# Reordering of the first FFN up-projection unit: operand order, weight-split timing, and the engine and order of the T-matrix preparation

A Trainium2 kernel in raw Bass, reviewed for correctness before it was run.

## The reference

~~~python
import jax, jax.numpy as jnp
from jax import lax
import numpy as np
D_MODEL = 1024
BATCH = 1
SEQ = 1024
DEPTH = 1
CHUNK = 64
RNN_WIDTH = 1024
RNN_HEADS = 8
RNN_HEAD_DIM = RNN_WIDTH // RNN_HEADS
CONV_WIDTH = 4
LRU_C = 8.0
SGU_WIDTH = 1024
SGU_GROUPS = 8
SGU_GROUP_DIM = SGU_WIDTH // SGU_GROUPS
SGU_BLOCK = 2 * CHUNK
D_FF = 3 * D_MODEL
FFN_CONV_WIDTH = 3
N_BRANCHES = 2
N_MOD = 6
EPS = 1e-6
IN_COLS = 2 * RNN_WIDTH + 2 * SGU_WIDTH + N_BRANCHES * D_MODEL
kernel_name = "hybrid_rglru_sgu_convffn_block"
def _rmsnorm(x, g):
    x32 = x.astype(jnp.float32)
    y = x32 * lax.rsqrt(jnp.mean(x32 * x32, axis=-1, keepdims=True) + EPS)
    return (y * g.astype(jnp.float32)).astype(x.dtype)
def _layernorm(x, g, b):
    x32 = x.astype(jnp.float32)
    mu = jnp.mean(x32, axis=-1, keepdims=True)
    var = jnp.mean(jnp.square(x32 - mu), axis=-1, keepdims=True)
    y = (x32 - mu) * lax.rsqrt(var + EPS)
    return (y * g.astype(jnp.float32) + b.astype(jnp.float32)).astype(x.dtype)
def _modulated_norm(x, g, shift, scale):
    return _rmsnorm(x, g) * (1.0 + scale[:, None, :]) + shift[:, None, :]
def _causal_dwconv(x, w, b):
    k_width = w.shape[0]
    seq = x.shape[1]
    xp = jnp.pad(x, ((0, 0), (k_width - 1, 0), (0, 0)))
    y = b + xp[:, 0:seq, :] * w[0]
    for k in range(1, k_width):
        y = y + xp[:, k:k + seq, :] * w[k]
    return y
def _block_diag(x, w, b):
    bsz, seq, _ = x.shape
    xh = x.reshape(bsz, seq, RNN_HEADS, RNN_HEAD_DIM)
    y = jnp.einsum("bshi,hij->bshj", xh, w)
    return y.reshape(bsz, seq, RNN_WIDTH) + b
def _lin_combine(left, right):
    a_l, u_l = left
    a_r, u_r = right
    return a_l * a_r, a_r * u_l + u_r
def _rg_lru(x, w_a, b_a, w_x, b_x, lam):
    r = jax.nn.sigmoid(_block_diag(x, w_a, b_a).astype(jnp.float32))
    i = jax.nn.sigmoid(_block_diag(x, w_x, b_x).astype(jnp.float32))
    log_a = LRU_C * r * jax.nn.log_sigmoid(lam.astype(jnp.float32))
    a = jnp.exp(log_a)
    mult = jnp.sqrt(-jnp.expm1(2.0 * log_a))
    u = mult * (i * x.astype(jnp.float32))
    _, h = lax.associative_scan(_lin_combine, (a, u), axis=1)
    return h.astype(x.dtype)
def _spatial_gating(u, v, ln_g, ln_b, w_s, b_s):
    bsz, seq, _ = v.shape
    n_blk = seq // SGU_BLOCK
    v = _layernorm(v, ln_g, ln_b)
    vb = v.reshape(bsz, n_blk, SGU_BLOCK, SGU_GROUPS, SGU_GROUP_DIM)
    mask = jnp.tril(jnp.ones((SGU_BLOCK, SGU_BLOCK), dtype=w_s.dtype))
    mixed = jnp.einsum("gts,bnsgd->bntgd", w_s * mask, vb)
    mixed = mixed + jnp.transpose(b_s)[None, None, :, :, None]
    return u * mixed.reshape(bsz, seq, SGU_WIDTH)
def setup_inputs(seed: int = 0) -> dict:
    key = jax.random.key(seed)
    ks = jax.random.split(key, 26)
    def nrm(k, shape, scale):
        return jax.random.normal(k, shape, jnp.float32) * scale
    a_c = jax.random.uniform(ks[12], (DEPTH, RNN_WIDTH), jnp.float32, 0.9, 0.999)
    s = a_c ** (1.0 / LRU_C)
    lru_lambda = jnp.log(s) - jnp.log1p(-s)
    return {
        "x": nrm(ks[0], (BATCH, SEQ, D_MODEL), 1.0),
        "c": nrm(ks[1], (BATCH, D_MODEL), 1.0),
        "w_ada": nrm(ks[2], (DEPTH, D_MODEL, N_MOD * D_MODEL), D_MODEL ** -0.5),
        "b_ada": nrm(ks[3], (DEPTH, N_MOD * D_MODEL), 0.02),
        "norm_mix_g": 1.0 + nrm(ks[4], (DEPTH, D_MODEL), 0.05),
        "w_in": nrm(ks[5], (DEPTH, D_MODEL, IN_COLS), D_MODEL ** -0.5),
        "rnn_conv_w": nrm(ks[6], (DEPTH, CONV_WIDTH, RNN_WIDTH), CONV_WIDTH ** -0.5),
        "rnn_conv_b": nrm(ks[7], (DEPTH, RNN_WIDTH), 0.02),
        "lru_w_a": nrm(ks[8], (DEPTH, RNN_HEADS, RNN_HEAD_DIM, RNN_HEAD_DIM), RNN_HEAD_DIM ** -0.5),
        "lru_b_a": nrm(ks[9], (DEPTH, RNN_WIDTH), 0.02),
        "lru_w_x": nrm(ks[10], (DEPTH, RNN_HEADS, RNN_HEAD_DIM, RNN_HEAD_DIM), RNN_HEAD_DIM ** -0.5),
        "lru_b_x": nrm(ks[11], (DEPTH, RNN_WIDTH), 0.02),
        "lru_lambda": lru_lambda,
        "sgu_ln_g": 1.0 + nrm(ks[13], (DEPTH, SGU_WIDTH), 0.05),
        "sgu_ln_b": nrm(ks[14], (DEPTH, SGU_WIDTH), 0.02),
        "sgu_w_s": nrm(ks[15], (DEPTH, SGU_GROUPS, SGU_BLOCK, SGU_BLOCK), SGU_BLOCK ** -0.5),
        "sgu_b_s": 1.0 + nrm(ks[16], (DEPTH, SGU_GROUPS, SGU_BLOCK), 0.1),
        "w_branch_a": nrm(ks[17], (DEPTH, RNN_WIDTH, D_MODEL), RNN_WIDTH ** -0.5),
        "w_branch_b": nrm(ks[18], (DEPTH, SGU_WIDTH, D_MODEL), SGU_WIDTH ** -0.5),
        "w_out": nrm(ks[19], (DEPTH, D_MODEL, D_MODEL), D_MODEL ** -0.5),
        "norm_ffn_g": 1.0 + nrm(ks[20], (DEPTH, D_MODEL), 0.05),
        "w_up": nrm(ks[21], (DEPTH, D_MODEL, 2 * D_FF), D_MODEL ** -0.5),
        "ffn_conv_w": nrm(ks[22], (DEPTH, FFN_CONV_WIDTH, 2 * D_FF), FFN_CONV_WIDTH ** -0.5),
        "ffn_conv_b": nrm(ks[23], (DEPTH, 2 * D_FF), 0.02),
        "w_down": nrm(ks[24], (DEPTH, D_FF, D_MODEL), D_FF ** -0.5),
        "norm_final_g": 1.0 + nrm(ks[25], (D_MODEL,), 0.05),
    }
def reference(x, c, w_ada, b_ada, norm_mix_g, w_in, rnn_conv_w, rnn_conv_b,
              lru_w_a, lru_b_a, lru_w_x, lru_b_x, lru_lambda,
              sgu_ln_g, sgu_ln_b, sgu_w_s, sgu_b_s,
              w_branch_a, w_branch_b, w_out,
              norm_ffn_g, w_up, ffn_conv_w, ffn_conv_b, w_down, norm_final_g):
    split_idx = [RNN_WIDTH, 2 * RNN_WIDTH, 2 * RNN_WIDTH + SGU_WIDTH,
                 2 * RNN_WIDTH + 2 * SGU_WIDTH, 2 * RNN_WIDTH + 2 * SGU_WIDTH + D_MODEL]
    c_act = jax.nn.silu(c)
    for l in range(DEPTH):
        mod = c_act @ w_ada[l] + b_ada[l]
        shift1, scale1, gate1, shift2, scale2, gate2 = jnp.split(mod, N_MOD, axis=-1)
        h = _modulated_norm(x, norm_mix_g[l], shift1, scale1)
        z = h @ w_in[l]
        xr, gr, zu, zv, ga, gb = jnp.split(z, split_idx, axis=-1)
        xr = _causal_dwconv(xr, rnn_conv_w[l], rnn_conv_b[l])
        y_a = _rg_lru(xr, lru_w_a[l], lru_b_a[l], lru_w_x[l], lru_b_x[l], lru_lambda[l])
        y_a = (y_a * jax.nn.gelu(gr)) @ w_branch_a[l]
        y_b = _spatial_gating(jax.nn.gelu(zu), jax.nn.gelu(zv), sgu_ln_g[l], sgu_ln_b[l],
                              sgu_w_s[l], sgu_b_s[l])
        y_b = y_b @ w_branch_b[l]
        merged = jax.nn.sigmoid(ga) * y_a + jax.nn.sigmoid(gb) * y_b
        x = x + gate1[:, None, :] * (merged @ w_out[l])
        h = _modulated_norm(x, norm_ffn_g[l], shift2, scale2)
        hid = _causal_dwconv(h @ w_up[l], ffn_conv_w[l], ffn_conv_b[l])
        act, val = jnp.split(hid, 2, axis=-1)
        x = x + gate2[:, None, :] * ((jax.nn.gelu(act) * val) @ w_down[l])
    return _rmsnorm(x, norm_final_g)
_drawn_inputs = setup_inputs
def setup_inputs(seed=0):
    import zlib
    import numpy as np
    out = dict(_drawn_inputs(seed))
    spreads = {}
    factors = {'lru_b_a': 38.301,
     'lru_b_x': 8.0,
     'sgu_ln_g': 6.996,
     'sgu_ln_b': 28.588,
     'ffn_conv_b': 6.072,
     'rnn_conv_b': 3.577,
     'sgu_b_s': 3.564,
     'norm_ffn_g': 2.725}
    for name, (base, spread) in spreads.items():
        noise = np.random.default_rng([zlib.crc32(name.encode()), seed]).standard_normal(out[name].shape)
        drawn = base * np.exp(spread * noise) if base else spread * noise
        out[name] = __import__('jax').numpy.asarray(drawn.astype(out[name].dtype))
    for name, factor in factors.items():
        out[name] = (out[name] * factor).astype(out[name].dtype)
    return out
~~~

## The kernel before

This version passed the check below.

Parts that the change does not touch are left out, as marked.

~~~python
from contextlib import ExitStack
import concourse.bass as bass
from concourse import mybir
F32 = mybir.dt.float32
F32R = mybir.dt.float32r
ALU = mybir.AluOpType
ACT = mybir.ActivationFunctionType
AX = mybir.AxisListType.X
P = 128
HALF = 512
EPS = 1e-6
LRU_C = 8.0
def build(nc, a, out):
    _, S, D = a["x"].shape
    KT = D // P
    NB = S // P
    G = a["sgu_w_s"].shape[1]
    FT = a["w_down"].shape[1] // P
    NG = FT // KT
    assert S == 2 * HALF and KT == 8 and G == KT and FT % KT == 0 and a["lru_w_a"].shape[2] == P
    CW = a["rnn_conv_w"].shape[1]
    FW = a["ffn_conv_w"].shape[1]
    ROWS = [
# ... lines 24 to 54 left out
    with ExitStack() as ctx:
        def sem(name):
            return ctx.enter_context(nc.semaphore(name))
        BASE = (nc.sbuf_base + 31) // 32 * 32
        KB = 1024
        TILE = 4 * S
        OFF = {}
# ... lines 62 to 70 left out
        QUAD = 8 * HALF * 4
        KH = KT // 2
        HALF_OP = KH * P * 4
# ... lines 74 to 124 left out
        HID_AT = [("H", 3 * QUAD), ("H", 3 * QUAD + QUAD // 2), ("T", TILE), ("H", 0)]
# ... lines 126 to 156 left out
        la4n = const("la4n", [KT])
        lt = const("lt", [6, KT])
        rs = const("rs", [KT])
        stats = const("stats", [2, 6])
        mv = const("mv", [2])
        sd = const("sd", [1])
        ss = const("ss", [KT])
        eps_t = const("eps_t", [1])
        rsd = const("rsd", [1])
        dsh1 = const("dsh1", [KH])
        dsh = const("dsh", [KH])
        assert coff[0] <= 4 * KB + 512, coff[0]
        def C(name, i=0, n=1):
            c0 = col[name] + i
            return pc[:, c0:c0 + n]
        N2_LAST, N2_ROOT = 2, 6
        XSLOT = (1, 2, 3)
        SCALE_AT = (0, 3, 6, 7, 8)
        COPIER = (1, 1, 0, 1, 1, 1, 0, 1)
        ps = [ctx.enter_context(nc.psum_tensor(f"ps{i}", [P, 2, HALF], F32)) for i in range(4)]
        def flat(t):
            return t[:, :, :].rearrange("p h t -> p (h t)")
        def blocks(t):
            return t[:, :, :].rearrange("p h (b t) -> p (h b) t", t=P)
        consts_made, eps_made, param_T, param_col = sem("consts_made"), sem("eps_made"), sem("param_T"), sem("param_col")
        x_landed = [sem(f"x_landed{i}") for i in range(4)]
        rows_landed = [sem(f"rows_landed{i}") for i in range(2)]
        scale_landed = [sem(f"scale_landed{i}") for i in range(KT // 2)]
        shift_landed = [[sem(f"shift_landed{h}_{i}") for i in range(KT // 2)] for h in range(2)]
        xT_psum, xT_copied = sem("xT_psum"), [sem("xT_copied_act"), sem("xT_copied_dve")]
        x_squared, x_root, x_diag, x_rbc = sem("x_squared"), sem("x_root"), sem("x_diag"), sem("x_rbc")
# ... lines 188 to 226 left out
        H = [slice(h * HALF, (h + 1) * HALF) for h in range(2)]
        HB = NB // 2
        SEQ = [("G", 0), ("G", 1)] + [("R", m) for m in range(KT)] + [("ZV", i) for i in range(4)]
        SEQ += [("G", g) for g in range(2, KT)] + [(kind, i) for kind in ("ZU", "A", "B", "O") for i in range(4)]
        NF = len(SEQ)
        SEQ += [("U", 0), ("U", 1)]
        for u in range(2, FT - 3):
            SEQ.append(("U", u))
            if u % 2 == 0:
                SEQ.append(("D", (u - 2) // 2))
        SEQ += [("U", FT - 3), ("U", FT - 2), ("U", FT - 1), ("D", FT // 2 - 2), ("D", FT // 2 - 1)]
        PLAIN = 2
        LASTD = FT // 2 - 1
        AT = {item: pos for pos, item in enumerate(SEQ)}
        BANKS = [(ps[2], ps[1]), (ps[0], ps[3])]
        V_BLOCK = {AT["G", 2 + b] if b < 6 else AT["ZU", b - 6]: b for b in range(NB)}
        ADA_AT = {AT["A", 1]: 0, AT["A", 2]: 1, AT["B", 0]: 2, AT["B", 1]: 3}
        def plain(item):
            return item[0] in "ABO" or item == ("G", 0) or item[0] == "U" and item[1] < PLAIN
        def left_of(item):
            if item[0] == "D":
                return [f"D{i}" for i in range(4)]
            if item == ("G", 0):
                return ("A11", "A21", "A12", "A22")
            return ("A11", "A12", "A21", "A22") if plain(item) else ("A11", "S1", "S2", "S4", "S3", "A12", "A22")
        first_op, n_ops, used_at, slot_of, loads, s_slots, block_unit = {}, 0, {}, [], {}, {}, {}
        n_used, n_loaded, n_s = 0, [0] * 6, 0
        spare = [(i, None) for i in range(6)]
        for item in SEQ:
            first_op[item] = n_ops
            names, own, loads[item] = left_of(item), {}, []
            for name in ("A11", "A21", "A22", "A12") if len(names) == 7 else names:
                slot, freed_by = spare.pop(0)
                n_loaded[slot] += 1
                own[name] = (slot, raw_land[slot], 16 * n_loaded[slot])
                loads[item].append((name, slot, freed_by))
            if len(names) == 7:
                slot, freed_by = spare.pop(0)
# ... lines 265 to 281 left out
        NO = first_op["O", 0]
        NU = first_op["U", 0]
# ... lines 284 to 298 left out
        x_keep = nc.dram_tensor("x_keep", (P, KT, S), F32, kind="Internal").ap()
        ya_keep = nc.dram_tensor("ya_keep", (P, KT, S), F32, kind="Internal").ap()
        gate_keep = nc.dram_tensor("gate_keep", (P, 2 * KT, S), F32, kind="Internal").ap()
        block = ctx.enter_context(nc.Block())
        @block.sync
        def _(sp):
# ... lines 305 to 350 left out
            def ada_pieces(e, start, stop):
                ring = ada_ring[e // 2]
                for k in range(start, stop):
# ... lines 354 to 357 left out
                    elif e == 2:
                        sp.wait_ge(*used_at[first_op["B", 0] - 1])
                    else:
                        sp.wait_ge(ring_used, KT * e)
# ... lines 362 to 382 left out
            for pos in range(2, NF):
# ... lines 384 to 417 left out
                if SEQ[now] == ("ZU", 3):
                    sp.wait_ge(*used_at[first_op["ZU", 3]])
                    sp.dma_start(ya_raw[1][:, :, :], ya_keep[:, KH:KT, :]).then_inc(ya_landed[1], 16)
                if SEQ[now] == ("B", 3):
# ... lines 422 to 435 left out
        def _(pool):
            nc.gpsimd.memset(ident[:, :], 0.0).then_inc(consts_made, 1)
            pool.wait_ge(consts_made, 1)
            nc.gpsimd.affine_select(out=ident[:, :], in_=ident[:, :], compare_op=ALU.not_equal, fill=1.0, base=0,
                                    pattern=[[-1, P]], channel_multiplier=1).then_inc(consts_made, 1)
            nc.gpsimd.memset(ones[:, :], 1.0).then_inc(consts_made, 1)
            def weight_sums(item, parts=(0, 1)):
                n0, at = first_op[item], s_slots[item]
                made = 4 * block_unit[item]
                a11, a21, a22, a12 = (raw[at[x][0]][:, :, :] for x in ("A11", "A21", "A22", "A12"))
                s1 = raw[at["S1"][0]][:, :, :]
                if 0 in parts:
                    if at["S1"][1] is not None:
                        pool.wait_ge(f_lo, at["S1"][1] + 1)
                    pool.wait_ge(at["A21"][1], at["A21"][2])
                    pool.wait_ge(at["A22"][1], at["A22"][2])
                    nc.gpsimd.tensor_tensor(s1, a21, a22, ALU.add).then_inc(s_made, 1)
                    pool.wait_ge(at["A11"][1], at["A11"][2])
                    pool.wait_ge(s_made, made + 1)
                    nc.gpsimd.tensor_tensor(a21, a11, a21, ALU.subtract).then_inc(s_made, 1)
                if 1 in parts:
                    pool.wait_ge(f_lo, n0 + 1)
                    pool.wait_ge(s_made, made + 2)
                    nc.gpsimd.tensor_tensor(a11, s1, a11, ALU.subtract).then_inc(s_made, 1)
                    pool.wait_ge(f_lo, n0 + 2)
                    pool.wait_ge(at["A12"][1], at["A12"][2])
                    pool.wait_ge(s_made, made + 3)
                    nc.gpsimd.tensor_tensor(s1, a12, a11, ALU.subtract).then_inc(s_made, 1)
            pool.wait_ge(tn_ready, KH)
            pool.wait_ge(scale_psum, 1)
            nc.gpsimd.tensor_tensor(t1w[:, :, :], tn[:, 0:KH, H[1]], tn[:, 0:KH, H[0]], ALU.subtract).then_inc(u_made, 1)
            weight_sums(SEQ[1], (0,))
            pool.wait_ge(tn_ready, KT)
            pool.wait_ge(u_made, 1)
            pool.wait_ge(spilled, 16)
            nc.gpsimd.tensor_tensor(u2w[:, :, :], tn[:, KH:KT, H[1]], t1w[:, :, :], ALU.subtract).then_inc(u_made, 1)
            nc.gpsimd.tensor_tensor(t3w[:, :, :], tn[:, KH:KT, H[1]], tn[:, 0:KH, H[1]], ALU.subtract).then_inc(u_made, 1)
            weight_sums(SEQ[1], (1,))
            pool.wait_ge(u_made, 2)
            nc.gpsimd.tensor_tensor(u4w[:, :, :], tn[:, KH:KT, H[0]], u2w[:, :, :], ALU.subtract).then_inc(u_made, 1)
            for pos in range(2, AT["A", 0]):
                weight_sums(SEQ[pos])
                m = prev_unit(pos, "R", 2)
                if m is not None:
                    pool.wait_ge(scanned, m + 1)
                    nc.gpsimd.tensor_tensor(ti[m % 2][:, :], ti[m % 2][:, :], gg[m % 2][:, :], ALU.mult).then_inc(y_ready, 1)
                if SEQ[pos] == ("ZV", 0):
                    pool.wait_ge(ws_landed, 16)
                    nc.gpsimd.affine_select(out=ws_raw[:, :, :], in_=ws_raw[:, :, :], compare_op=ALU.is_ge, fill=0.0, base=0,
                                            pattern=[[0, G], [-1, P]], channel_multiplier=1).then_inc(ws_masked, 1)
            pool.wait_ge(t2_made, KH)
            pool.wait_ge(norm_lo, 3 * KT)
            nc.gpsimd.tensor_tensor(t4w[:, :, :], b21[:, 0, :, :].bitcast(F32), t2w[:, :, :], ALU.subtract).then_inc(t4_made, 1)
            pool.wait_ge(t4_made, 1)
            nc.gpsimd.tensor_tensor(t4w[:, :, :], t4w[:, :, :], b21[:, 1, :, :].bitcast(F32), ALU.add).then_inc(t4_made, 1)
            for u in range(PLAIN, FT):
                weight_sums(("U", u))
            for i in range(2 * KT):
                h = i // KT
                pool.wait_ge(sqf_ready, i + 1)
                if i % KT == 0:
                    pool.wait_ge(t_lo, 4)
                    nc.gpsimd.tensor_copy(qf[:, H[h]], sqf[i % 4][:, :]).then_inc(qf_added, 1)
                else:
                    pool.wait_ge(qf_added, i)
                    nc.gpsimd.tensor_tensor(qf[:, H[h]], qf[:, H[h]], sqf[i % 4][:, :], ALU.add).then_inc(qf_added, 1)
        @block.tensor
        def _(pe):
            PRODUCTS = ((0, 0), (0, 1), (1, 0))
            def token_sums(psum, h, q=q):
                for j in range(HB):
                    last = nc.tensor.matmul(psum[:, j:j + 1], q[:, h * HALF + j * P:h * HALF + (j + 1) * P],
                                            ones[:, 0:1], start=True, stop=True)
                last.then_inc(ss_ready, 1)
            def norm_scale(h):
                pe.wait_ge(diag_ready, h + 1)
                nc.tensor.matmul(ps[3][:, h, :], ones[:, :],
# ... lines 513 to 536 left out
            pe.wait_ge(cact_ready, 1)
            def column_sums(acc, n, psum):
                for j in range(n):
                    last = nc.tensor.matmul(psum[:, j:j + 1], acc[:, j * P:(j + 1) * P], ones[:, 0:1], start=True, stop=True)
# ... lines 541 to 555 left out
            def set_free(pos, tile):
# ... lines 557 to 569 left out
                if tile == 0 and e is not None:
                    pe.wait_ge(mod_ready, e + 1)
            def three(bank, left, lk, right, rk, first, last, onto=False):
                for w, x in PRODUCTS:
                    done = nc.tensor.matmul(bank, left[:, w, lk, :], right[:, x, rk, :],
                                            start=(first and w == 0 and x == 0), stop=(last and w == 1),
                                            skip_group_check=onto)
                return done
            def product7(bank, n, right, onto=False):
                ready(n)
                for k in range(KH):
                    done = three(bank, wop[n % 4], k, right, k, not onto and k == 0, k == KH - 1, onto)
                done.then_inc(used, 1)
            def unit(pos, t_sem=None, between=None):
                act_t, val_t = BANKS[pos % 2]
# ... lines 585 to 612 left out
                product7(val_t[:, 0, :], n0 + 6, t4q, True)
            def plain_unit(banks, n0, right, free, k_sem=None):
                for s, psum in enumerate(banks):
                    free(s)
# ... lines 617 to 628 left out
            BLOCKS = ((b11, b12), (b21, b22))
            def normed(k, x, h):
                return BLOCKS[k // KH][h][:, x, k % KH, :]
            def first_gates():
                for e in range(2):
                    pe.wait_ge(xT_copied[e], COPIER.count(e))
                for k in range(KT):
                    pe.wait_ge(norm_lo, k + 1)
                    for s, psum in enumerate(BANKS[0]):
                        n = 2 * (k // KH) + s
# ... lines 639 to 644 left out
                        if k % KH == KH - 1:
                            done.then_inc(used, 1)
                    if k == 2:
                        pe.wait_ge(s1_ready, 1)
# ... lines 649 to 722 left out
            def proj_free(i):
                def free(s):
                    if i == 0:
                        pe.wait_ge(mb_done, KT - 1 - s)
                    else:
                        pe.wait_ge(x2_ready, 2 * i + s - 1)
                return free
            for i in range(3):
                plain_unit([ps[0], ps[1]], first_op["O", i], merged, proj_free(i), mg_lo if i == 0 else None)
            def proj_half(s, h, middle=None):
                for k in range(KT):
# ... lines 734 to 741 left out
                    if h == 1 and k % KH == KH - 1:
                        done.then_inc(used, 1)
                if h == 0:
                    done.then_inc(half_done, 1)
            for s in range(2):
                pe.wait_ge(x2_ready, KT - 3 + s)
                proj_half(s, 0)
            def first_sums():
                pe.wait_ge(mb_done, KT)
                pe.wait_ge(q2_half, 2)
                token_sums(ps[3][:, 1, :], 0)
            def second_sums():
                pe.wait_ge(ss_root, 1)
                pe.wait_ge(q2_added, KT)
                token_sums(ps[3][:, 1, :], 1)
            proj_half(0, 1, first_sums)
            norm_scale(0)
            proj_half(1, 1)
            def second_unit(pos):
                pe.wait_ge(norm_lo, 3 * KT)
                pe.wait_ge(x2_ready, KT)
                plain_unit(BANKS[pos % 2], first_op[SEQ[pos]], normed, lambda s: None)
            def first_unit():
                left = (b11, b21)
                for s, psum in enumerate(BANKS[0]):
                    if s:
                        norm_scale(1)
                        pe.wait_ge(x2_ready, KT)
                    for k in range(KT):
                        n = NU + 2 * s + k // KH
                        pe.wait_ge(norm_lo, KT + k + 1)
                        if k % KH == 0:
                            ready(n)
                        if s == 0 and k == KH:
                            second_sums()
                        three(psum[:, 0, :], wop[n % 4], k % KH, left[k // KH], k % KH, k == 0, k == KT - 1)
                turns = [(k, s) for k in range(KH) for s in range(2)]
                turns += [(k, s) for s in range(2) for k in range(KH, KT)]
                right = (b12, b22)
                for k, s in turns:
                    if s == 0:
                        pe.wait_ge(norm_lo, 2 * KT + k + 1)
                    done = three(BANKS[0][s][:, 1, :], wop[(NU + 2 * s + k // KH) % 4], k % KH, right[k // KH], k % KH,
                                 k == 0, k == KT - 1)
                    if (k, s) in ((KH - 1, 0), (KT - 1, 0), (KT - 2, 1), (KT - 1, 1)):
                        done.then_inc(used, 1)
            def down(j, pos):
                n0 = first_op["D", j]
                for m in range(KT):
                    psum = BANKS[pos % 2][m % 2]
                    if m < 2:
                        set_free(pos, m)
                    else:
                        pe.wait_ge(down_used, KT * j + m - 1)
                    for kk in range(2):
                        n = n0 + 2 * (m // 4) + kk
                        ready(n)
                        pe.wait_ge(hid_lo, 2 * j + kk + 1)
                        x_of = hid[hid_slot(2 * j + kk)]
                        for w, x in ((0, 0), (0, 1), (1, 0)):
                            for h in range(2):
                                done = nc.tensor.matmul(psum[:, h, :], wop[n % 4][:, w, m % 4, :], x_of[:, x, H[h]],
                                                        start=(kk == 0 and w == 0 and x == 0), stop=(kk == 1 and w == 1))
                    done.then_inc(tile_done, 1)
            first_unit()
            for pos in range(NF, len(SEQ) - 1):
# ... lines 808 to 815 left out
            def last_down(i):
# ... lines 817 to 823 left out
                for kk in range(2):
# ... lines 825 to 828 left out
                    for w, x in ((0, 0), (0, 1), (1, 0)):
                        done = nc.tensor.matmul(quarter[i % 4], wop[n % 4][:, w, m % 4, :], x_of[:, x, H[h]],
                                                start=(kk == 0 and w == 0 and x == 0), stop=(kk == 1 and w == 1))
                done.then_inc(tile_done, 1)
            def out_block(i, upto=KT, start=0):
                psum = BANKS[0][i % 2]
# ... lines 835 to 865 left out
        def _(act):
            epsc = eps_t[:, 0:1]
            def hi(n):
                slot, landed, count = slot_of[n]
                act.wait_ge(landed, count)
                if n >= 4:
                    act.wait_ge(*used_at[n - 4])
                nc.scalar.activation(wop[n % 4][:, 0, :, :], raw[slot][:, :, :], ACT.Copy).then_inc(f_hi, 1)
            def snap(pos, i):
                act_t, val_t = BANKS[pos % 2]
                base = 3 * block_unit[SEQ[pos]]
                u2 = snap_u2r if pos <= AT["ZV", 0] else snap_u2
                dst, src = ((snap_p1, val_t[:, 0, :]), (snap_p5, act_t[:, 1, :]), (u2, val_t[:, 0, :]))[i]
                act.wait_ge(*used_at[first_op[SEQ[pos]] + i])
                if base:
                    act.wait_ge(joined, base - (0, 1, 2)[i])
# ... lines 882 to 1051 left out
            def ya_high(k):
                act.wait_ge(ya_landed[k // KH], 16)
                if k < 6:
                    act.wait_ge(*used_at[first_op["ZU", 3] + (1, 2, 4)[k // 2]])
                else:
                    act.wait_ge(ya_lo, KH)
                nc.scalar.activation(ya_split[:, k, 0, :], ya_raw[k // KH][:, k % KH, :], ACT.Copy).then_inc(ya_hi, 1)
            def yb_high(k):
                act.wait_ge(yb_ready, k + 1)
                if k < 6:
                    act.wait_ge(*used_at[first_op["A", 0] - 1])
                else:
                    act.wait_ge(ya_lo, KT)
                nc.scalar.activation(yb_split[k][:, 0, :], vv[:, k, :], ACT.Copy).then_inc(yb_hi, 1)
            OUT = {"G": gate_tanh, "ZV": v_gelu, "ZU": u_gelu}
# ... lines 1067 to 1142 left out
            def proj(m):
                act.wait_ge(x2_ready, m + 1)
                if m:
                    act.wait_ge(q2_added, m)
                nc.scalar.activation(sq[:, :], xT[:, m, :], ACT.Square).then_inc(sq2_ready, 1)
                hi(NO + 2 * m + 4)
                hi(NO + 2 * m + 5)
            def square(m, h, read, added, done):
                act.wait_ge(read, added)
                nc.scalar.activation(sq[:, H[h]], xT[:, m, H[h]], ACT.Square).then_inc(done, 1)
            def token_root(h, psum, count):
                act.wait_ge(ss_ready, count)
                nc.scalar.activation(rs[:, HB * h:HB * h + HB], psum[:, 0:HB], ACT.Sqrt, bias=epsc, scale=1.0 / D)\
# ... lines 1156 to 1160 left out
            root_table()
            act.wait_ge(x2_half, 1)
            square(KT - 2, 0, q2_added, KT - 2, sq2_half)
            act.wait_ge(x2_half, 2)
            square(KT - 1, 0, q2_half, 1, sq2_half)
            token_root(0, ps[3][:, 1, :], 1)
            act.wait_ge(x2_ready, KT - 1)
            square(KT - 2, 1, q2_added, KT - 2, sq2_ready)
            hi(NU)
            hi(NU + 1)
            for n in range(2 * KT):
                h, k = divmod(n, KT)
                act.wait_ge(nt_ready, n + 1)
                if h == 0:
                    scaled, piece = nt_half[n % 4], (b11, b21)[k // KH]
                else:
                    scaled, piece = (n12, n22)[k // KH][:, k % KH, :], (b12, b22)[k // KH]
                nc.scalar.activation(piece[:, 0, k % KH, :], scaled, ACT.Identity,
                                     bias=mod[:, 3 * KT + k:3 * KT + k + 1]).then_inc(norm_hi, 1)
                if n == N2_LAST:
                    act.wait_ge(x2_ready, KT)
                    square(KT - 1, 1, q2_added, KT - 1, sq2_ready)
                if n == N2_ROOT:
                    token_root(1, ps[3][:, 1, :], 2)
                    hi(NU + 2)
                    hi(NU + 3)
            def tap(u, s, pos):
                n0, slot = first_op["U", u], hid_slot(u)
                if u < PLAIN:
                    act.wait_ge(*used_at[n0 + 2 * s + 1])
                else:
                    tile_done_at(pos, s)
                if s == 0 and u >= 3 and u < FT - 1:
                    act.wait_ge(tile_done, KT * ((u - 3) // 2 + 1))
                if s == 0 and u == 2:
                    act.wait_ge(t_lo, 4)
                f = u + s * FT
                nc.scalar.activation(hidw[slot][:, 1 - s, :], flat(BANKS[pos % 2][s]), ACT.Identity, bias=C("ffn_conv_b", f),
                                     scale=C("ffn_conv_w2", f)).then_inc(tap0b if s else tap0a, 1)
            def gelu(u):
                ca = hidw[hid_slot(u)][:, 1, :]
                act.wait_ge(ca_ready, u + 1)
                nc.scalar.activation(ca, ca, ACT.Gelu_apprx_tanh).then_inc(ga_ready, 1)
            def hid_high(u):
                slot = hid_slot(u)
                act.wait_ge(g_ready, u + 1)
                nc.scalar.activation(hid[slot][:, 0, :], hidw[slot][:, 1, :], ACT.Copy).then_inc(hid_hi, 1)
            def t_high(i):
                dst, src = ((t1q, t1w), (t2q, t2w), (t3q, t3w), (t4q, t4w))[i]
                if i == 0:
                    act.wait_ge(t1_made, 1)
                elif i == 3:
                    act.wait_ge(t4_made, 2)
                    act.wait_ge(*used_at[first_op["U", 1] + 3])
                else:
                    act.wait_ge(t2_made, KH)
                    act.wait_ge(t3_made, KH)
                nc.scalar.activation(dst[:, 0, :, :], src[:, :, :], ACT.Copy).then_inc(t_hi, 1)
            hi(NU + 4)
            hi(NU + 5)
            tap(0, 0, NF)
            hi(NU + 6)
            hi(NU + 7)
            t_high(0)
            tap(0, 1, NF)
            hi(NU + 8)
            gelu(0)
            t_high(1)
            hi(NU + 9)
            t_high(2)
            hid_high(0)
            hi(NU + 10)
            tap(1, 0, NF + 1)
            before = 1
            for pos in range(NF, len(SEQ) - 1):
                kind, u = SEQ[pos]
                n0 = first_op[kind, u]
                if kind == "U" and u >= PLAIN:
                    for w in range(7):
                        if w in (1, 2, 3):
                            snap(pos, w - 1)
                        if w == 0 and before is not None:
                            tap(before, 1, pos - 1)
# ... lines 1244 to 1302 left out
        def _(dve):
            V = nc.vector
# ... lines 1305 to 1311 left out
            def lo(n):
                dve.wait_ge(f_hi, n + 1)
                V.tensor_tensor(wop[n % 4][:, 1, :, :], raw[slot_of[n][0]][:, :, :], wop[n % 4][:, 0, :, :].bitcast(F32),
                                ALU.subtract).then_inc(f_lo, 1)
            def join(pos, i):
                act_t, val_t = BANKS[pos % 2]
                n0, base = first_op[SEQ[pos]], 3 * block_unit[SEQ[pos]]
                u2 = snap_u2r if pos <= AT["ZV", 0] else snap_u2
                out_b, in_b, kept, left, taken = (
                    (act_t[:, 1, :], act_t[:, 1, :], u2, n0 + 3, 3),
                    (val_t[:, 1, :], val_t[:, 0, :], snap_p5, n0 + 4, 2),
                    (act_t[:, 0, :], act_t[:, 0, :], snap_p1, n0 + 5, 1))[i]
                dve.wait_ge(*used_at[left])
                dve.wait_ge(snapped, base + taken)
                V.tensor_tensor(out_b, in_b, kept[:, :], ALU.add).then_inc(joined, 1)
# ... lines 1327 to 1330 left out
            TERMS = 9
            V.memset(eps_t[:, :], EPS).then_inc(eps_made, 1)
            for i in range(NB):
# ... lines 1334 to 1336 left out
                if i == 3:
# ... lines 1338 to 1341 left out
                    V.tensor_tensor(lt[:, 0, :], lt[:, 2, :], lam, ALU.max).then_inc(lam_e, 1)
            def mod_piece(acc, w, k, done=None):
                if k == 0:
                    ins = V.tensor_scalar(acc[:, :], w, cact[:, 0:1], None, ALU.mult)
                else:
                    ins = V.scalar_tensor_tensor(acc[:, :], w, cact[:, k:k + 1], acc[:, :], ALU.mult, ALU.add)
                if done is not None:
                    ins.then_inc(done, 1)
                else:
                    step(ins)
# ... lines 1352 to 1581 left out
            def gate_a(m):
                n0 = first_op["A", m // 2]
                dve.wait_ge(*used_at[n0 + 2 * (m % 2) + 1])
                dve.wait_ge(tg_back[m % 2], 16 * (m // 2 + 1))
                dve.wait_ge(yb_lo, m + 1)
                V.scalar_tensor_tensor(xT[:, m, :], tg[m % 2][:, :], 1.0, flat(BANKS[AT["A", m // 2] % 2][m % 2]),
                                       ALU.add, ALU.mult).then_inc(ma_done, 1)
            def gate_b(m):
                n0 = first_op["B", m // 2]
                dve.wait_ge(*used_at[n0 + 2 * (m % 2) + 1])
                dve.wait_ge(tg_back[m % 2], 16 * (KT // 2 + m // 2 + 1))
                if m:
# ... lines 1594 to 1598 left out
            def merged_low(k):
                dve.wait_ge(mg_hi, k + 1)
                V.tensor_tensor(merged_split[:, k, 1, :], xT[:, k, :], merged_split[:, k, 0, :].bitcast(F32),
                                ALU.subtract).then_inc(mg_lo, 1)
            for pos in range(AT["A", 0], NF - 4):
                kind, i = SEQ[pos]
# ... lines 1605 to 1641 left out
            def rms_diag(h):
                dve.wait_ge(ss_root, 1 + h)
                step(inverse_root(h))
                V.tensor_tensor(diag[:, HB * h:HB * h + HB, :], ident[:, :].unsqueeze(1).to_broadcast([P, HB, P]),
                                rs[:, HB * h:HB * h + HB].unsqueeze(2).to_broadcast([P, HB, P]), ALU.mult)\
                 .then_inc(diag_ready, 1)
            def add_square_half(h, squared, n_squared, added, n_added, done):
                dve.wait_ge(squared, n_squared)
                dve.wait_ge(added, n_added)
                V.tensor_tensor(q[:, H[h]], q[:, H[h]], sq[:, H[h]], ALU.add).then_inc(done, 1)
            def add_square(m):
                dve.wait_ge(sq2_ready, m + 1)
# ... lines 1654 to 1658 left out
            def proj(m):
                dve.wait_ge(*used_at[NO + 2 * m + 1])
                dve.wait_ge(x_back[m // KH], 16)
                V.scalar_tensor_tensor(xT[:, m, :], flat(ps[m % 2]), g1h[:, m:m + 1], xT[:, m, :], ALU.mult, ALU.add)\
                 .then_inc(x2_ready, 1)
                add_square(m)
                lo(NO + 2 * m + 4)
                lo(NO + 2 * m + 5)
            def proj_half(s, h):
                m = KT - 2 + s
                if h:
                    dve.wait_ge(*used_at[NO + 2 * m + 1])
                else:
                    dve.wait_ge(half_done, s + 1)
                V.scalar_tensor_tensor(xT[:, m, H[h]], ps[s][:, h, :], g1h[:, m:m + 1], xT[:, m, H[h]],
                                       ALU.mult, ALU.add).then_inc(x2_ready if h else x2_half, 1)
            for m in range(6):
                proj(m)
# ... lines 1677 to 1685 left out
            lo(NU + 1)
            V.tensor_tensor(dsh[:, :], mod[:, 3 * KT + KH:4 * KT], mod[:, 3 * KT:3 * KT + KH], ALU.subtract).then_inc(dsh_ready, 1)
            def scaled_of(n):
                h, k = divmod(n, KT)
                return (n12, n22)[k // KH][:, k % KH, :] if h else nt_half[n % 4]
            def h2_scaled(n):
# ... lines 1692 to 1694 left out
                if h == 0 and n >= 4:
                    dve.wait_ge(norm_lo, KT + n - 3)
                V.scalar_tensor_tensor(scaled_of(n), xT[:, k, H[h]], s2[:, k:k + 1], ps[3][:, h, :],
                                       ALU.mult, ALU.mult).then_inc(nt_ready, 1)
            def h2_lo(n):
# ... lines 1700 to 1702 left out
                V.scalar_tensor_tensor(piece[:, 1, k % KH, :], scaled_of(n),
                                       mod[:, 3 * KT + k:3 * KT + k + 1], piece[:, 0, k % KH, :].bitcast(F32),
                                       ALU.add, ALU.subtract).then_inc(norm_lo, 1)
            for h in range(2):
                first_n = KT * h
                for k in range(2):
                    h2_scaled(first_n + k)
                for k in range(KT):
                    n = first_n + k
                    h2_lo(n)
                    if k + 2 < KT:
                        h2_scaled(n + 2)
                    if n == N2_LAST:
                        proj_half(1, 1)
                    if n == N2_LAST + 1:
                        add_square_half(1, sq2_ready, KT, q2_added, KT - 1, q2_added)
                    if n == N2_ROOT:
                        dve.wait_ge(q2_added, KT)
                        rms_diag(1)
                        lo(NU + 2)
                        lo(NU + 3)
            dve.wait_ge(x2_ready, KT)
            conv_at = {}
            def conv_tap(u, s, d, pos):
                dst, src = hidw[hid_slot(u)][:, 1 - s, :], flat(BANKS[pos % 2][s])
                f, k = u + s * FT, FW - 1 - d
                if d == 1:
                    dve.wait_ge(tap0b if s else tap0a, u + 1)
                else:
                    dve.wait_ge(vch, conv_at[u, s])
                tap = V.scalar_tensor_tensor(dst[:, d:S], src[:, 0:S - d],
                                             C("ffn_conv_w01" if k < 2 else "ffn_conv_w2", k % 2 * 2 * FT + f), dst[:, d:S],
                                             ALU.mult, ALU.add)
                if d == 1:
                    conv_at[u, s] = step_number(tap)
                else:
                    tap.then_inc(cb_ready if s else ca_ready, 1)
            def gate_mul(u):
                w = hidw[hid_slot(u)]
# ... lines 1742 to 1744 left out
            def hid_low(u):
                slot = hid_slot(u)
                dve.wait_ge(hid_hi, u + 1)
                V.tensor_tensor(hid[slot][:, 1, :], hidw[slot][:, 1, :], hid[slot][:, 0, :].bitcast(F32),
                                ALU.subtract).then_inc(hid_lo, 1)
            def evict(j, m, pos):
                dve.wait_ge(tile_done, KT * j + m + 1)
                V.scalar_tensor_tensor(xT[:, m, :], flat(BANKS[pos % 2][m % 2]), mod[:, 5 * KT + m:5 * KT + m + 1],
                                       xT[:, m, :], ALU.mult, ALU.add).then_inc(down_used, 1)
            def t_low(i):
                dst, src = ((t1q, t1w), (t2q, t2w), (t3q, t3w), (t4q, t4w))[i]
                dve.wait_ge(t_hi, i + 1)
                if i == 1:
                    dve.wait_ge(t4_made, 1)
                V.tensor_tensor(dst[:, 1, :, :], src[:, :, :], dst[:, 0, :, :].bitcast(F32), ALU.subtract).then_inc(t_lo, 1)
            dve.wait_ge(norm_lo, 3 * KT)
            for k in range(KH):
                V.scalar_tensor_tensor(t1w[:, k, :], n12[:, k, :], mod[:, 3 * KT + k:3 * KT + k + 1],
                                       b11[:, 0, k, :].bitcast(F32), ALU.add, ALU.subtract).then_inc(t1_part, 1)
            lo(NU + 4)
            dve.wait_ge(t1_part, KH)
            V.tensor_tensor(t1w[:, :, :], t1w[:, :, :], b11[:, 1, :, :].bitcast(F32), ALU.subtract).then_inc(t1_made, 1)
            lo(NU + 5)
            dve.wait_ge(t1_made, 1)
            for k in range(KH):
                V.scalar_tensor_tensor(t2w[:, k, :], n22[:, k, :], mod[:, 3 * KT + KH + k:3 * KT + KH + k + 1],
                                       t1w[:, k, :], ALU.add, ALU.subtract).then_inc(t2_made, 1)
            lo(NU + 6)
            lo(NU + 7)
            dve.wait_ge(dsh_ready, 2)
            for k in range(KH):
                V.scalar_tensor_tensor(t3w[:, k, :], n22[:, k, :], dsh[:, k:k + 1], n12[:, k, :],
                                       ALU.add, ALU.subtract).then_inc(t3_made, 1)
            conv_tap(0, 0, 1, 0)
            conv_tap(0, 0, 2, 0)
            t_low(0)
            conv_tap(0, 1, 1, 0)
            conv_tap(0, 1, 2, 0)
            lo(NU + 8)
            gate_mul(0)
            lo(NU + 9)
            t_low(1)
            hid_low(0)
            lo(NU + 10)
            t_low(2)
            before = 1
            for pos in range(NF, len(SEQ) - 1):
                kind, u = SEQ[pos]
                n0 = first_op[kind, u]
                if kind == "U" and u >= PLAIN:
                    for w in range(7):
                        if w >= 4:
                            join(pos, w - 4)
                        if w == 0 and before is None:
                            evict(SEQ[pos - 1][1], KT - 1, pos - 1)
                        if before is not None:
                            if w == 0:
                                conv_tap(before, 0, 1, pos - 1)
                                conv_tap(before, 0, 2, pos - 1)
                            if w in (1, 2):
# ... lines 1805 to 1868 left out
def kernel(**inputs):
# ... lines 1870 to 1874 left out
    for name, value in inputs.items():
        value = np.ascontiguousarray(value)
        arrays[f"in_{name}"] = value
        aps[name] = nc.dram_tensor(f"in_{name}", value.shape, mybir.dt.from_np(value.dtype), kind="ExternalInput").ap()
    out = nc.dram_tensor("out_x", inputs["x"].shape, F32, kind="ExternalOutput").ap()
# ... lines 1880 to 1883 left out
~~~

## The change

The change lets the first up-projection unit use each normalised row block for both output tiles as soon as it is ready, instead of finishing one tile before starting the other. Its four weight operands therefore take the order A11, A21, A12, A22, and the last two are split earlier in the norm loop. The two subtract/add steps that make `t4w` move from the GPSIMD engine to the vector engine, so GPSIMD can start the weight sums of unit 2 at once. The scalar and vector queues after the norm are reordered so that `tap(0, 1)` and the first convolutions are issued sooner.

~~~diff
--- before.py
+++ after.py
@@ -168,9 +168,9 @@
         assert coff[0] <= 4 * KB + 512, coff[0]
         def C(name, i=0, n=1):
             c0 = col[name] + i
             return pc[:, c0:c0 + n]
-        N2_LAST, N2_ROOT = 2, 6
+        N2_WEIGHTS, N2_LAST, N2_ROOT = 1, 2, 6
         XSLOT = (1, 2, 3)
         SCALE_AT = (0, 3, 6, 7, 8)
         COPIER = (1, 1, 0, 1, 1, 1, 0, 1)
         ps = [ctx.enter_context(nc.psum_tensor(f"ps{i}", [P, 2, HALF], F32)) for i in range(4)]
@@ -245,9 +245,9 @@
             return item[0] in "ABO" or item == ("G", 0) or item[0] == "U" and item[1] < PLAIN
         def left_of(item):
             if item[0] == "D":
                 return [f"D{i}" for i in range(4)]
-            if item == ("G", 0):
+            if item in (("G", 0), ("U", 0)):
                 return ("A11", "A21", "A12", "A22")
             return ("A11", "A12", "A21", "A22") if plain(item) else ("A11", "S1", "S2", "S4", "S3", "A12", "A22")
         first_op, n_ops, used_at, slot_of, loads, s_slots, block_unit = {}, 0, {}, [], {}, {}, {}
         n_used, n_loaded, n_s = 0, [0] * 6, 0
@@ -482,13 +482,8 @@
                 if SEQ[pos] == ("ZV", 0):
                     pool.wait_ge(ws_landed, 16)
                     nc.gpsimd.affine_select(out=ws_raw[:, :, :], in_=ws_raw[:, :, :], compare_op=ALU.is_ge, fill=0.0, base=0,
                                             pattern=[[0, G], [-1, P]], channel_multiplier=1).then_inc(ws_masked, 1)
-            pool.wait_ge(t2_made, KH)
-            pool.wait_ge(norm_lo, 3 * KT)
-            nc.gpsimd.tensor_tensor(t4w[:, :, :], b21[:, 0, :, :].bitcast(F32), t2w[:, :, :], ALU.subtract).then_inc(t4_made, 1)
-            pool.wait_ge(t4_made, 1)
-            nc.gpsimd.tensor_tensor(t4w[:, :, :], t4w[:, :, :], b21[:, 1, :, :].bitcast(F32), ALU.add).then_inc(t4_made, 1)
             for u in range(PLAIN, FT):
                 weight_sums(("U", u))
             for i in range(2 * KT):
                 h = i // KT
@@ -762,29 +757,29 @@
                 pe.wait_ge(x2_ready, KT)
                 plain_unit(BANKS[pos % 2], first_op[SEQ[pos]], normed, lambda s: None)
             def first_unit():
                 left = (b11, b21)
-                for s, psum in enumerate(BANKS[0]):
-                    if s:
-                        norm_scale(1)
-                        pe.wait_ge(x2_ready, KT)
-                    for k in range(KT):
-                        n = NU + 2 * s + k // KH
-                        pe.wait_ge(norm_lo, KT + k + 1)
+                pe.wait_ge(x2_half, 2)
+                for k in range(KT):
+                    pe.wait_ge(norm_lo, KT + k + 1)
+                    if k == KH + 1:
+                        second_sums()
+                    for s, psum in enumerate(BANKS[0]):
+                        n = NU + 2 * (k // KH) + s
                         if k % KH == 0:
                             ready(n)
-                        if s == 0 and k == KH:
-                            second_sums()
                         three(psum[:, 0, :], wop[n % 4], k % KH, left[k // KH], k % KH, k == 0, k == KT - 1)
+                norm_scale(1)
+                pe.wait_ge(x2_ready, KT)
                 turns = [(k, s) for k in range(KH) for s in range(2)]
                 turns += [(k, s) for s in range(2) for k in range(KH, KT)]
                 right = (b12, b22)
                 for k, s in turns:
                     if s == 0:
                         pe.wait_ge(norm_lo, 2 * KT + k + 1)
-                    done = three(BANKS[0][s][:, 1, :], wop[(NU + 2 * s + k // KH) % 4], k % KH, right[k // KH], k % KH,
+                    done = three(BANKS[0][s][:, 1, :], wop[(NU + 2 * (k // KH) + s) % 4], k % KH, right[k // KH], k % KH,
                                  k == 0, k == KT - 1)
-                    if (k, s) in ((KH - 1, 0), (KT - 1, 0), (KT - 2, 1), (KT - 1, 1)):
+                    if k in (KH - 1, KT - 1):
                         done.then_inc(used, 1)
             def down(j, pos):
                 n0 = first_op["D", j]
                 for m in range(KT):
@@ -1179,16 +1174,17 @@
                                      bias=mod[:, 3 * KT + k:3 * KT + k + 1]).then_inc(norm_hi, 1)
                 if n == N2_LAST:
                     act.wait_ge(x2_ready, KT)
                     square(KT - 1, 1, q2_added, KT - 1, sq2_ready)
+                if n == N2_WEIGHTS:
+                    hi(NU + 2)
+                    hi(NU + 3)
                 if n == N2_ROOT:
                     token_root(1, ps[3][:, 1, :], 2)
-                    hi(NU + 2)
-                    hi(NU + 3)
             def tap(u, s, pos):
                 n0, slot = first_op["U", u], hid_slot(u)
                 if u < PLAIN:
-                    act.wait_ge(*used_at[n0 + 2 * s + 1])
+                    act.wait_ge(*used_at[n0 + (2 * s + 1 if u else 2 + s)])
                 else:
                     tile_done_at(pos, s)
                 if s == 0 and u >= 3 and u < FT - 1:
                     act.wait_ge(tile_done, KT * ((u - 3) // 2 + 1))
@@ -1217,16 +1213,16 @@
                     act.wait_ge(t3_made, KH)
                 nc.scalar.activation(dst[:, 0, :, :], src[:, :, :], ACT.Copy).then_inc(t_hi, 1)
             hi(NU + 4)
             hi(NU + 5)
+            t_high(0)
             tap(0, 0, NF)
             hi(NU + 6)
+            tap(0, 1, NF)
             hi(NU + 7)
-            t_high(0)
-            tap(0, 1, NF)
+            t_high(1)
             hi(NU + 8)
             gelu(0)
-            t_high(1)
             hi(NU + 9)
             t_high(2)
             hid_high(0)
             hi(NU + 10)
@@ -1715,13 +1711,14 @@
                     if n == N2_LAST:
                         proj_half(1, 1)
                     if n == N2_LAST + 1:
                         add_square_half(1, sq2_ready, KT, q2_added, KT - 1, q2_added)
+                    if n == N2_WEIGHTS + 1:
+                        lo(NU + 2)
+                        lo(NU + 3)
                     if n == N2_ROOT:
                         dve.wait_ge(q2_added, KT)
                         rms_diag(1)
-                        lo(NU + 2)
-                        lo(NU + 3)
             dve.wait_ge(x2_ready, KT)
             conv_at = {}
             def conv_tap(u, s, d, pos):
                 dst, src = hidw[hid_slot(u)][:, 1 - s, :], flat(BANKS[pos % 2][s])
@@ -1769,25 +1766,29 @@
             for k in range(KH):
                 V.scalar_tensor_tensor(t2w[:, k, :], n22[:, k, :], mod[:, 3 * KT + KH + k:3 * KT + KH + k + 1],
                                        t1w[:, k, :], ALU.add, ALU.subtract).then_inc(t2_made, 1)
             lo(NU + 6)
+            conv_tap(0, 0, 1, 0)
+            conv_tap(0, 0, 2, 0)
             lo(NU + 7)
+            conv_tap(0, 1, 1, 0)
+            conv_tap(0, 1, 2, 0)
+            t_low(0)
             dve.wait_ge(dsh_ready, 2)
             for k in range(KH):
                 V.scalar_tensor_tensor(t3w[:, k, :], n22[:, k, :], dsh[:, k:k + 1], n12[:, k, :],
                                        ALU.add, ALU.subtract).then_inc(t3_made, 1)
-            conv_tap(0, 0, 1, 0)
-            conv_tap(0, 0, 2, 0)
-            t_low(0)
-            conv_tap(0, 1, 1, 0)
-            conv_tap(0, 1, 2, 0)
             lo(NU + 8)
+            dve.wait_ge(t2_made, KH)
+            V.tensor_tensor(t4w[:, :, :], b21[:, 0, :, :].bitcast(F32), t2w[:, :, :], ALU.subtract).then_inc(t4_made, 1)
+            dve.wait_ge(t4_made, 1)
+            V.tensor_tensor(t4w[:, :, :], t4w[:, :, :], b21[:, 1, :, :].bitcast(F32), ALU.add).then_inc(t4_made, 1)
             gate_mul(0)
+            t_low(1)
             lo(NU + 9)
-            t_low(1)
+            t_low(2)
+            lo(NU + 10)
             hid_low(0)
-            lo(NU + 10)
-            t_low(2)
             before = 1
             for pos in range(NF, len(SEQ) - 1):
                 kind, u = SEQ[pos]
                 n0 = first_op[kind, u]
~~~

## The check

The check is the build for the chip, then a run in the instruction-level simulator with its race detector on. The run must end, and the outputs must be finite and agree with the reference within bounds. The ways it can end:

A. it passes
B. a data race: two accesses to the same memory (SBUF, PSUM or DRAM) that nothing orders, a PSUM bank conflict among them
C. a semaphore race: a wait that different increments can meet, or an increment or clear that is not ordered with a wait and can change what the wait sees
D. deadlock or hang: instructions wait on each other for ever, whether the build finds the cycle, the simulator stops, or the run times out
E. NaN or inf turns up in an output or on the way
F. wrong values: finite, but they differ from the reference by more than the check allows
G. a read of memory that was never written or still holds another tile's data, or an access out of bounds
H. the build refuses the kernel: no space, an operand or instruction that the hardware rules do not allow, or a check of the builder such as low-precision accumulation
I. the chip stops the program with an error

## The review, before the run

**Operand order of U0.** `left_of` now gives A11, A21, A12, A22. Both matmul loops index `NU + 2 * (k // KH) + s`, the rule `first_gates` already uses with that name order. A21 is therefore s=1, low k, at NU+1, and A12 is s=0, high k, at NU+2. U1 keeps the old order and `plain_unit`.

**`used` counts.** `turns` is (0..3, both s), then (4..7, s=0), then (4..7, s=1). `if k in (KH - 1, KT - 1)` fires at (3,0), (3,1), (7,0), (7,1): four increments that finish NU, NU+1, NU+2, NU+3 in order. `tap(0, s)` waits `used_at[n0 + 2 + s]`, so tile 0 is read after (7,0) and tile 1 after (7,1). `hi(NU+4..7)` wait for the same four counts, so no `wop` buffer is refilled early.

**PSUM.** U0 uses ps[2] and ps[1].
- ps[1][:,0,:] was last read by the vector engine's `proj_half(1, 0)`. The new `pe.wait_ge(x2_half, 2)` covers that, since `x2_half` gets exactly two increments.
- ps[1][:,1,:] is written only after `x2_ready` reaches KT.
- Each half is a full 2 KiB bank. By the Trainium skill's PSUM page, interleaved groups in different banks clear nothing of each other's and do not collide.
- `second_sums` and `norm_scale(1)` stay in ps[3][:,1,:]. The sum columns are overwritten only after `diag_ready` 2, which follows `ss_root` 2.

**Deadlock in the norm loop.** At n=1 ACT runs `hi(NU+2)` and `hi(NU+3)`, which wait for NO+14 and NO+15. Those are PE's `proj_half(1, 1)`, which comes right after `norm_scale(0)` and needs nothing from ACT at n≥1.
- The raw slots of NU+2 and NU+3 were freed by the lows of NO+12 and NO+13, long before.
- DVE's `lo(NU+2)` at n=2 follows those highs.
- PE at k=5 waits for `norm_lo` 14 and `q2_added` 8. DVE reaches the latter at n=3, before `h2_lo(5)`.
- `token_root(1)` at n=6 then has its sums, and `rms_diag(1)` precedes `h2_lo(7)`. No cycle.

**Deadlock after the norm.**
- ACT `t_high(0)` needs `t1_made`, which needs `lo(NU+4)`, already served by `hi(NU+4)`.
- DVE `lo(NU+6)` needs ACT past `tap(0,0)`; `lo(NU+7)` needs ACT past `tap(0,1)`.
- `t_high(1)` needs `t3_made` 4. DVE reaches that after `t_low(0)`, with no later ACT step required.
- `gate_mul(0)` precedes `hid_high(0)`, which precedes `hi(NU+10)` and `lo(NU+10)`. `t_low(2)` follows `t_high(2)`.
- Pool needs `lo(NU+6)` for S1 and `lo(NU+8)` for S2. Both come earlier than their consumers.

**`t4w` on DVE.** DVE has already waited for `norm_lo` 3*KT, waits `t2_made` KH before the first operation, and waits `t4_made` 1 before the second. `t4_made` still reaches 2 for `t_high(3)`. `t_low(1)` comes after the last read of `t2w`. Pool's removed waits guarded only these two operations; `weight_sums` has its own landing and `f_lo` waits.

**Least trusted: overlays in the layout that is not shown.** `t_low(0)` now precedes the `t3w` reads of n12 and n22, and `t_high(0)` runs before U0 ends.
- Previously `t_high(0)` had no ordering against `t2w` or `t3w`, so t1q's high half cannot sit on n12 or n22.
- U1 still reads every b block afterwards, so that half cannot sit on one of them either.
- The wait on `t4_made` in `t_low(1)` fits lows computed in place on the w buffers. `t_low(0)` then overwrites only t1w, whose last other readers are covered: `t_high(0)` by the wait for `t_hi`, and the `t2w` steps, earlier on DVE, by the wait on `vch` in `conv_tap(0, 0, 2, 0)`.
- `tap(0, ·)` already wrote hidw[0] without waiting for `t3_made`, so moving the convolutions ahead of `t3w` adds no overlap.

**Numerics.** The fp32 expressions and the k order per bank are unchanged.

A 87%, B 5%, C 1%, D 2%, E 0.5%, F 3%, G 0.5%, H 0.5%, I 0.5%.

Forecast: A

## The result

The version passed the check. It also gave the right result on a Trainium2 chip.

## Which parts matter

Each of these was run through the same check:

- the change without its part at lines 486 to 778 (from `pool.wait_ge(t2_made, KH)`) of the kernel before: failed with a data race ("RaceCondition: Single-core race (core 0) / WRITE(t4w_134) without proper synchronization with prior op WRITE(t4w_134) which is Pool instruction #115, but this WRITE is only synchronized with Pool instructions through #113. / Prior Instruction I-1347 :  PL TensorTensor wait:S[t4_made]>=1 out=[dt.float32@t4w_134_set:[[2048, 128], [1, 2048]]] in=[dt.float32@t4w_134_set:[[2048, 128], [1, 2048]], dt.float32@yq_49_set+6144:[[16384, 128], [1, 2048]]] op=AluOpType.add  update:S[t4_made]++1")
- the change without its part at lines 1190 to 1228 (from `act.wait_ge(*used_at[n0 + 2 * s + 1])`) of the kernel before: failed with a data race ("PsumBankConflict: PSUM bank conflict (core 0): Activation READ(ps2) and the earlier PE WRITE(ps2) both use PSUM bank 5, partitions 0-31, and nothing orders them: the earlier instruction is PE instruction #3648 and engine Activation is only synchronized with PE instructions through #3642. Two engines may not access one 2048-byte PSUM bank within the same 32-partition quadrant at the same time, reads included and whether or not their bytes overlap (here partitions 0-127 on PE and 0-127 on Activation): the bank is one single-ported RAM per partition and the")
- the change without its part at lines 1773 to 1789 (from `lo(NU + 7)`) of the kernel before: deadlocked ("DeadlockException: Deadlock detected! / simulate(): machine quiescent with 17 timeline(s) still parked — deadlock: /   core 0 I-11458: parked on SemWait { wait: SyncWait { sync_type: semaphore, id: 241, ant_name: Some("ca_ready"), wait_mode: sem_ge_imm, wait_value: Some(2), wait_reg: None }, receive_overhead_ns: 8 }")

## Why

**The operand order and the count of `used`.** With `left_of` giving U0 the names A11, A21, A12, A22, the index `NU + 2 * (k // KH) + s` selects A11 and A21 for the low k, then A12 and A22 for the high k. The `turns` list runs k 0 to 3 with both tiles, then k 4 to 7 on tile 0, then k 4 to 7 on tile 1. The line `if k in (KH - 1, KT - 1)` fires at (3,0), (3,1), (7,0) and (7,1), so four increments release NU to NU+3 in order.

Tile 0 is therefore whole at the third increment and tile 1 at the fourth. `act.wait_ge(*used_at[n0 + (2 * s + 1 if u else 2 + s)])` asks for exactly these.

The run without the part from `act.wait_ge(*used_at[n0 + 2 * s + 1])` shows the slip. The old wait takes the second increment for tile 0, at (3,1), while the turns (4,0) to (7,0) still write `ps[2][:, 1, :]`. The simulator reported Activation READ(ps2) against PE WRITE(ps2) on bank 5, the second bank of ps[2] if the four tensors lie in order. That run also kept the old ACT order, so it says nothing of that order by itself.

**`t4w` has one owner.** DVE now makes both writes: the first after `dve.wait_ge(t2_made, KH)`, the second after `dve.wait_ge(t4_made, 1)`. `t4_made` still reaches 2 for `t_high(3)`.

- Without the part from `pool.wait_ge(t2_made, KH)`, Pool still makes `t4w` while DVE does too. The run failed on two unordered writes of `t4w`, one of them Pool's add. The first loop of `first_unit` also kept its old form in that run, while the lines after `turns` were the new ones, but the race was what the run reported, so it tests nothing about the matmul order.
- Without the part from `lo(NU + 7)`, neither engine makes `t4w`. In DVE code order, `t_low(1)` stands before the loop over `pos` and waits for `t4_made` 1, which nobody gives. `conv_tap(1, 0, 2, ...)` comes later, in the loop. So `ca_ready` stays at the single increment from `conv_tap(0, 0, 2, 0)`. The wait for 2 is that of `gelu(1)` on ACT, and the message shows `ca_ready` with `wait_value: Some(2)`. DVE's place is read from the code; the message prints one of 17 parked timelines.

**PSUM at the start of U0.** Both tiles now start together, so `ps[1][:, 0, :]` is written sooner. `pe.wait_ge(x2_half, 2)` puts that after DVE's `proj_half(1, 0)` has read it. `pe.wait_ge(x2_ready, KT)` guards `ps[1][:, 1, :]` until DVE's `proj_half(1, 1)` has read it. Leaving out the first wait was not run; DVE's program order and the `norm_lo` wait may already cover it.

**Progress in the norm loop.** ACT's `hi(NU + 2)` and `hi(NU + 3)` wait for the last two operands of `proj_half(1, 1)` on PE, which precedes `first_unit`. `second_sums` before k = 5 needs `q2_added` KT, which DVE gives at n = 3, before the `norm_lo` increment of n = 5. There is no circle.

**Not settled.** Changing `left_of` alone, the earlier weight splits alone, and the new order of `t_high`, `t_low` and the convolutions alone were not run. The offsets of the T buffers lie in omitted lines; beyond the review's argument, the passing check and the chip run are what vouch for their overlaps. No timing is shown.

## On a chip

The version also gave the right result on a Trainium2 chip, so the usual doubt is answered for that run. It does not show that every timing is safe, and the Trainium skill's PSUM page says that colliding accesses can return wrong data near the edge of the overlap even without an error. Whether the reordering is faster is not shown.

## The review in hindsight

The review forecast A and was right. The deciding step was counting the four increments of `used` against the new turns and matching them with `used_at[n0 + 2 + s]`: "so tile 0 is read after (7,0) and tile 1 after (7,1)". The run with the old tap wait failed at exactly that place, with a PSUM bank conflict on ps2.

Its treatment of `t4w` also held. It checked that `t4_made` still reaches 2 and that the removed Pool waits served only the two moved operations. The runs with one side of the move left out gave a race and a deadlock.

The weaker part is the one it named itself. The overlap of t1q and the w buffers is argued from what the earlier version ordered or left unordered, not from offsets. The pass agrees with that argument but does not prove each step. That is a limit of the omitted lines rather than an error.

## What to carry to other kernels

When matmuls of several output tiles are interleaved, list the turns and mark where each completion count fires; then check which count means that a given tile is whole, since a wait that was right for the old order can release a reader while PE still writes the bank. When work moves from one engine to another, removal and addition are one change: keeping both gave two unordered writers, and dropping both left a semaphore short and the kernel deadlocked. Guard PSUM by bank, as the Trainium skill's PSUM page says, and check each bank that the new order touches earlier.
